# A change to a kernel

A Trainium2 kernel in Tile. Each change is traced through the code before it is run; then its result is given, and at the end why.

## The inputs

From the reference program:

~~~python
D_MODEL = 1024
BATCH = 1
SEQ = 256
DEPTH = 1
ATTN_HEADS = 8
HEAD_DIM = 64
ATTN_W = ATTN_HEADS * HEAD_DIM
MOBA_BLOCK = 256
MOBA_TOPK = 3
Q_CHUNK = 64
POOL_GROUPS = 4
POOL_GROUP_W = 128
POOL_W = POOL_GROUPS * POOL_GROUP_W
POOL_WINDOWS = (2, 4, 8, 16)
NUM_BUCKETS = 32
MAX_DISTANCE = 128
D_FF = 2816
CONV_W = 3
EPS = 1e-6
IN_W = 3 * ATTN_W + POOL_W + 2 * D_MODEL
DEPTH_2 = 2
N_MIXERS = 2
A_Q_HEADS = D_MODEL // HEAD_DIM
A_KV_HEADS = A_Q_HEADS // 4
A_GROUP = A_Q_HEADS // A_KV_HEADS
WINDOW = 128
B_HEADS = D_MODEL // HEAD_DIM
BLOCK = 128
REL_BUCKETS = 32
REL_MAX_DIST = 128
FORGET_BIAS_INIT = 2.0
N_A_LAYERS = (DEPTH_2 + 1) // 2
N_B_LAYERS = DEPTH_2 // 2
A_IN = (A_Q_HEADS + 2 * A_KV_HEADS) * HEAD_DIM
B_IN = 3 * B_HEADS * HEAD_DIM + B_HEADS
_drawn_inputs = setup_inputs
def setup_inputs(seed=0):
    out = dict(first_inputs(seed))
    for name, value in second_inputs(seed + 1).items():
        if name != "x":
            out[name + "_2"] = value
    return out
def setup_inputs(seed=0):
    import zlib
    import numpy as np
    out = dict(_drawn_inputs(seed))
    spreads = {}
    factors = {'ada_b': 3.575,
     'norm1_g': 8.0,
     'q_norm_g': 8.0,
     'k_norm_g': 8.0,
     'rel_bias': 8.0,
     'pool_scale': 8.0,
     'w_branch_attn': 6.409,
     'norm2_g': 8.0,
     'conv_b': 8.0,
     'norm_g_2': 7.436,
     'swa_q_g_2': 8.0,
     'swa_k_g_2': 8.0,
     'swa_sink_2': 64.0,
     'fox_b_f_2': 28.769,
     'fox_q_g_2': 8.0,
     'fox_k_g_2': 8.0}
    for name, (base, spread) in spreads.items():
        noise = np.random.default_rng([zlib.crc32(name.encode()), seed]).standard_normal(out[name].shape)
        drawn = base * np.exp(spread * noise) if base else spread * noise
        out[name] = __import__('jax').numpy.asarray(drawn.astype(out[name].dtype))
    for name, factor in factors.items():
        out[name] = (out[name] * factor).astype(out[name].dtype)
    return out
~~~

## The kernel

This version passes the check below. Parts that the changes do not touch are left out, as marked.

~~~python
from collections import deque
from contextlib import ExitStack
import numpy as np
import concourse.bass as bass
from concourse import mybir
F32 = mybir.dt.float32
F32R = mybir.dt.float32r
AF = mybir.ActivationFunctionType
ALU = mybir.AluOpType
AX = mybir.AxisListType
P = 128
S = 256
D = 1024
KT = 8
# ... lines 15 to 22 left out
_SM = [
    ("c", 8), ("c2", 8), ("adab", 48), ("adab2", 144), ("n1g", 8), ("n2g", 8), ("ng2", 48),
    ("qg", 1), ("kg", 1), ("sqg", 1), ("skg", 1), ("fqg", 1), ("fkg", 1), ("psc", 4),
    ("cw", 132), ("cb", 44), ("sink", 16), ("fb", 1), ("poolw", 512), ("rb", 8), ("rb2", 16),
]
_CS = [("ident", 128), ("flip", 128), ("tri", 256), ("mask", 256), ("inv", 64)]
_OH = 766
def _cols(spec):
    at, out = 0, {}
    for n, w in spec:
        out[n] = (at, at + w)
        at += w
    return out, at
SMC, NSM = _cols(_SM)
CSC, NCS = _cols(_CS)
class K:
    def __init__(self, ctx, tc, a, out):
# ... lines 40 to 50 left out
        self.ps = ep("ps", space=PS)
# ... lines 52 to 55 left out
        self.n_prep = 0
        self.n_unit = 0
        self.used = 0
        self.ready = deque()
        self.side = deque()
        self.pairs = deque()
        self.n_done = 0
# ... lines 63 to 68 stand in the diff
        self.mods = {}
    def add_w(self, src, cols, cuts):
        self.items.append(dict(kind="w", src=src, cols=cols, cuts=cuts))
    def add_ada(self, pair, k, mode):
        self.items.append(dict(kind="ada", src=self.a["ada1" if pair < 3 else "ada2"][pair if pair < 3 else pair - 3, k],
                               cols=2048, pair=pair, k=k, mode=mode))
    def pump(self):
        while self.n_dma < len(self.items) and (self.n_dma < RING or self.items[self.n_dma - RING].get("done")):
            it = self.items[self.n_dma]
            if self.n_dma in self.hooks:
                self.hooks.pop(self.n_dma)()
            t = self.wr.tile([P, 2048], F32, name=f"w{self.n_dma}", tag="w")
# ... lines 81 to 87 stand in the diff
        it = self.items[self.n_prep]
# ... lines 89 to 94 stand in the diff
            self.pump()
            return True
        if self.n_unit >= self.used + UNITS:
            return False
        j = it.setdefault("at", 0)
        lo_c, hi_c = it["cuts"][j], it["cuts"][j + 1]
        n = hi_c - lo_c
        hi = self.sp.tile([P, 1024], F32R, name=f"h{self.n_unit}", tag="uh")
# ... lines 103 to 127 stand in the diff
            self.credit -= 1
            self.side_step()
    def side_step(self):
        while self.side:
            try:
                next(self.side[0])
                return True
# ... lines 135 to 137 left out
    def aux_step(self):
        for g in list(self.aux):
            if next(g, self) is self:
                self.aux.remove(g)
    def flush_side(self):
        while self.aux or self.side:
            self.aux_step()
            self.side_step()
    def soon(self, g):
        if next(g, self) is not self:
            self.aux.append(g)
    def run_deferred(self, now=False):
        todo, self.deferred = self.deferred, []
        for it in todo:
            it[0] -= 1
            if it[0] < 0 or now:
                it[1]()
            else:
                self.deferred.append(it)
    def sm(self, name, j=0, w=1):
        lo = SMC[name][0] + j
        return self.smt[:, lo : lo + w]
    def cs(self, name, lo=0, hi=None):
        b, e = CSC[name]
        return self.cst[:, b + lo : e if hi is None else b + hi]
    def ptile(self, tag, bufs=1, cols=512, name=None):
        return self.ps.tile([P, cols], F32, name=name or tag, tag=tag, bufs=bufs)
    def mm(self):
        t = self.ps.tile([P, 2, 512], F32, name="mm", tag="mm", bufs=2)
        return t[:, :, :S], [t[:, 0, :S], t[:, 1, :S]]
    def mm_wide(self):
        t = self.ps.tile([P, 2, 512], F32, name="mm", tag="mm", bufs=2)
        return t, [t[:, 0, :W1], t[:, 1, :W1]]
    def wtile(self, shape, tag, bufs, dt=F32):
        return self.wk.tile(shape, dt, name=tag, tag=tag, bufs=bufs)
# ... lines 173 to 177 left out
        self.nc.vector.tensor_tensor(lo, src, hi.bitcast(F32), op=ALU.subtract)
    def ada(self, it):
        self.run_deferred(it["k"] == 0)
        nc, p, k = self.nc, it["pair"], it["k"]
        st = self.pair.setdefault(p, dict(acc=False, pe=None, part=False, n=0))
# ... lines 183 to 216 left out
    def ada_done(self, p):
        nc = self.nc
        st = self.pair[p]
# ... lines 220 to 231 left out
        bias = self.sm("adab", p * 16, 16) if p < 3 else self.sm("adab2", (p - 3) * 16, 16)
# ... lines 233 to 254 left out
    def square(self, n):
        nc = self.nc
        sq = self.wtile([P, S], "sq", 3)
# ... lines 258 to 271 left out
    def fresh(self, key):
# ... lines 273 to 276 left out
        self.hs = [(hh[:, n], hl[:, n]) for n in range(KT)]
        b = self.mods[key + ("b",)].unsqueeze(2).broadcast_to([P, KT, 2])
        nc.scalar.copy(hh[:, :, S:], b)
        nc.vector.tensor_tensor(hl[:, :, S:], b, hh[:, :, S:].bitcast(F32), op=ALU.subtract)
    def warm(self):
        self.nc.scalar.activation(self.junk, self.ones[:, :1], AF.Abs_reciprocal_sqrt)
    def rstd(self):
        nc = self.nc
        eps = 1024 * EPS
        ss = self.ptile("S", 2)[:, :S]
        nc.tensor.matmul(ss, self.ones, self.nacc, start=True, stop=True)
        y = self.wtile([P, S], "ny", 1)
        nc.scalar.activation(y, ss, AF.Abs_reciprocal_sqrt, bias=self.eps)
        t = self.wtile([P, S], "nu", 1)
# ... lines 291 to 294 left out
    def norm(self, y, lo=0, hi=KT):
        nc = self.nc
        a, b = self.mods[self.key + ("a",)], self.mods[self.key + ("b",)]
        ts = {}
        for n in range(lo, hi + 1):
            if n < hi:
                ts[n] = self.wtile([P, S], "nt", 3)
                nc.vector.scalar_tensor_tensor(ts[n], self.x[n], a[:, n : n + 1], y, op0=ALU.mult, op1=ALU.mult)
                nc.scalar.activation(self.hs[n][0][:, :S], ts[n], AF.Identity, bias=b[:, n : n + 1])
            if n > lo:
                m = n - 1
                nc.vector.scalar_tensor_tensor(self.hs[m][1][:, :S], ts[m], b[:, m : m + 1], self.hs[m][0][:, :S].bitcast(F32),
                                               op0=ALU.add, op1=ALU.subtract)
        self.h = [(u[:, :S], v[:, :S]) for u, v in self.hs]
    def first(self, i):
        self.run_deferred()
        wide, outs = self.mm_wide()
        if i == 0:
            self.prep(1)
        self.ws(outs, self.hs[:4], stop=False)
        hi, lo, n = self.unit()
# ... lines 316 to 321 stand in the diff
            self.quiet = False
        z = self.wtile([P, 2, S], "qn", 2)
        bw = self.wtile([P, 2], "bw", 2)
        self.nc.vector.tensor_copy(bw, wide[:, :, S])
        self.nc.vector.tensor_tensor(z, wide[:, :, :S], self.y.unsqueeze(1).broadcast_to([P, 2, S]), op=ALU.mult)
        return z, bw
    def ws(self, outs, xs, start=True, stop=True, wide=256, unit=None, base=0, used=1):
        hi, lo, n = unit or self.unit()
        rows = n // wide
        assert rows == len(xs)
        for r in range(rows):
            xh, xl = xs[r]
            for j, o in enumerate(outs):
                c = r * wide + base + j * P
                a, z = start and r == 0, stop and r == rows - 1
                self.nc.tensor.matmul(o, hi[:, c : c + P], xh, start=a, stop=False)
                self.nc.tensor.matmul(o, hi[:, c : c + P], xl, start=False, stop=False)
                self.nc.tensor.matmul(o, lo[:, c : c + P], xh, start=False, stop=z)
            if r == rows - 1:
                self.used += used
            self.tick(stop and r == rows - 1)
    def xs(self, outs, xs, start=True, stop=True):
        hi, lo, n = self.unit()
        rows = n // 256
        for r in range(rows):
            xh, xl = xs[r]
            wh, wl = hi[:, r * 256 : r * 256 + 256], lo[:, r * 256 : r * 256 + 256]
            for j, o in enumerate(outs):
                t = slice(j * P, j * P + P)
# ... lines 351 to 354 left out
            if r == rows - 1:
                self.used += 1
            self.tick(stop and r == rows - 1)
    def proj(self, how):
        self.run_deferred()
        both, outs = self.mm()
        how(outs, self.h[:4], stop=False)
        how(outs, self.h[4:], start=False)
        return both
    def ffn(self, gate, after, conv=False):
# ... lines 365 to 367 left out
        for i in range(FT):
            if i < 2:
                self.soon((self.conv_act if conv else self.act)(i, gh(i), *self.first(i)))
            else:
                self.soon((self.conv_act if conv else self.act)(i, gh(i), self.proj(self.ws)))
        for j in range(4):
            _, outs = self.mm()
            us = [4, 4, 4, 4, 3, 3]
            at = 0
            for n, u in enumerate(us):
                if n % 2 == 0:
                    self.run_deferred()
                xs = [gh(at + q) for q in range(u)]
                at += u
# ... lines 382 to 391 stand in the diff
            nc.scalar.activation(s, z[:, 0], AF.Silu, bias=bw[:, 0:1])
        yield
        if bw is None:
            nc.vector.tensor_tensor(s, s, z[:, 1], op=ALU.mult)
        else:
            nc.vector.scalar_tensor_tensor(s, z[:, 1], bw[:, 1:2], s, op0=ALU.add, op1=ALU.mult)
        yield
        nc.scalar.copy(dst[0], s)
        yield
        nc.vector.tensor_tensor(dst[1], s, dst[0].bitcast(F32), op=ALU.subtract)
    def conv_act(self, i, dst, z, bw=None):
        nc = self.nc
        if bw is not None:
            for j in range(2):
                nc.scalar.activation(z[:, j], z[:, j], AF.Identity, bias=bw[:, j : j + 1])
# ... lines 407 to 413 stand in the diff
        for j in range(2):
            w = self.sm("cw", 3 * (j * FT + i), 3)
            for d in (1, 2):
                nc.vector.scalar_tensor_tensor(ys[j][:, d:], z[:, j, : S - d], w[:, 2 - d : 3 - d], ys[j][:, d:],
                                               op0=ALU.mult, op1=ALU.add)
        yield
        yield
        yield
        s, v = ys
        nc.scalar.activation(s, s, AF.Silu)
        yield
        nc.vector.tensor_tensor(s, s, v, op=ALU.mult)
        yield
        nc.scalar.copy(dst[0], s)
        yield
        nc.vector.tensor_tensor(dst[1], s, dst[0].bitcast(F32), op=ALU.subtract)
    def resid(self, outs, j, gate):
        g = self.mods[gate]
        for i in range(2):
            n = 2 * j + i
            self.nc.vector.scalar_tensor_tensor(self.x[n], outs[i], g[:, n : n + 1], self.x[n], op0=ALU.mult, op1=ALU.add)
    def to_norm(self, key):
        def f(j):
            if j == 0:
                self.fresh(key)
            if j == 1:
                self.warm()
            for n in (2 * j, 2 * j + 1):
                self.square(n)
            for n in (2 * j, 2 * j + 1):
                self.factor(n)
# ... lines 445 to 448 left out
    def qk(self, both, dst, gains, then=None, by="ident"):
        nc = self.nc
        sq = self.wtile([P, 2, 256], "qn", 2)
        nc.scalar.activation(sq, both, AF.Square)
        yield
        r = self.wtile([P, 8], "r8", 2)
        nc.vector.tensor_reduce(r, sq.rearrange("p t (h d) -> p (t h) d", d=64), axis=AX.X, op=ALU.add)
        nc.vector.tensor_scalar(r, r, 64 * EPS, None, op0=ALU.add)
        nc.gpsimd.tensor_tensor(r, r, self.mhalf, op=ALU.pow)
        yield
        yield
        yield
        qn = self.wtile([P, 2, 256], "qn", 2)
        for t in range(2):
            nc.vector.tensor_tensor(qn[:, t].rearrange("p (h d) -> p h d", d=64), both[:, t].rearrange("p (h d) -> p h d", d=64),
                                    r[:, 4 * t : 4 * t + 4].unsqueeze(2).broadcast_to([P, 4, 64]), op=ALU.mult)
        yield
        yield
        yield
        yield
        ps = self.ptile("T")
        for j in range(2):
            for t in range(2):
                nc.tensor.transpose(ps[:, j * 256 + t * P : j * 256 + t * P + P], qn[:, t, j * P : j * P + P], self.cs(by))
        for d, g in zip(dst, gains):
            nc.scalar.activation(d, ps.rearrange("p (j s) -> p j s", j=2), AF.Identity, scale=g)
        if then is not None:
            then()
    def attend(self, pairs):
        self.pairs.extend(pairs)
# ... lines 479 to 504 stand in the diff
            self.side_step()
        while self.aux:
            self.aux_step()
    def scores(self, pr):
        nc = self.nc
        pr["s"] = []
        for i in range(2):
            ps = self.ptile("S", 2)
            nc.tensor.matmul(ps[:, 0:128], pr["qT"][:, 0:128], pr["kz"][i][:, 0:128], start=True, stop=True, skip_group_check=True)
            nc.tensor.matmul(ps[:, 128:384], pr["qT"][:, 128:256], pr["kz"][i], start=True, stop=True, skip_group_check=True)
# ... lines 515 to 527 stand in the diff
            pr["p"].append(p)
            if sink is not None:
                nc.vector.tensor_scalar(st[:, 2, i], st[:, 0, i], self.sm("sink", sink[i]), None, op0=ALU.add)
        for i, p in enumerate(pr["p"]):
            for j, c in enumerate((slice(0, 128), slice(128, 384))):
                nc.scalar.activation(p[:, c], p[:, c], AF.Exp, bias=st[:, 0, i, j : j + 1], scale=-1.0, accum_out=st[:, 1, i, j : j + 1])
        if sink is not None:
            nc.scalar.activation(st[:, 2], st[:, 2], AF.Exp)
    def scale(self, pr):
        nc = self.nc
        st = pr["st"]
        if pr.get("sink") is not None:
            nc.vector.tensor_tensor(st[:, 1], st[:, 1], st[:, 2], op=ALU.add)
        nc.vector.reciprocal(st[:, 1], st[:, 1])
        for i, p in enumerate(pr["p"]):
            nc.vector.tensor_scalar(p[:, 0:128], p[:, 0:128], st[:, 1, i, 0:1], None, op0=ALU.mult)
            nc.vector.tensor_scalar(p[:, 128:384], p[:, 128:384], st[:, 1, i, 1:2], None, op0=ALU.mult)
    def turn(self, pr, i):
        nc = self.nc
        p = pr["p"][i]
        ps = self.ptile("T")
        for j in range(3):
            nc.tensor.transpose(ps[:, j * P : j * P + P], p[:, j * P : j * P + P], self.cs(pr["by"]))
        pt = self.wtile([P, 384], "pt", 2)
        nc.scalar.copy(pt, ps[:, :384])
        pr.setdefault("pt", []).append(pt)
    def values(self, pr):
        nc = self.nc
        o = self.ptile("O")
        for i in range(2):
            nc.tensor.matmul(o[64 * i : 64 * i + 64, 0:256], pr["v"][i][:, 0], pr["pt"][i][:, 0:256],
                             start=True, stop=False, skip_group_check=True)
        for i in range(2):
            nc.tensor.matmul(o[64 * i : 64 * i + 64, 128:256], pr["v"][i][:, 1], pr["pt"][i][:, 256:384],
                             start=False, stop=True, skip_group_check=True)
        self.split(*pr["dst"], o[:, :S])
# ... lines 564 to 566 left out
        ps = self.ptile("T")
# ... lines 568 to 576 left out
    def setup(self):
# ... lines 578 to 598 left out
        for i in range(2):
            t = cp.tile([P, 8, 32], F32, name=f"crep{i}")
            nc.vector.tensor_copy(t, self.cact[:, 8 * i : 8 * i + 8].unsqueeze(2).broadcast_to([P, 8, 32]))
            self.crep.append(t)
        self.nsink = cp.tile([P, 16], F32, name="nsink")
        nc.vector.tensor_scalar(self.nsink, self.sm("sink", 0, 16), -1.0, None, op0=ALU.mult)
        self.kg = {}
        for n in ("kg", "skg", "fkg"):
            t = cp.tile([P, 2], F32, name=f"{n}2")
            nc.vector.memset(t, 0.0)
            for i in range(2):
                q = slice(64 * i, 64 * i + 64)
                nc.vector.tensor_scalar(t[q, i : i + 1], self.sm(n)[q], 8.0, None, op0=ALU.mult)
            self.kg[n] = t
# ... lines 613 to 617 left out
    def biases(self):
        self.scr1 = self.toeplitz(self.sm("rb", 0, 8), 33, self.oh[:, 0:383], "scr1")
        self.scr2 = self.toeplitz(self.sm("rb2", 0, 16), 33, self.oh[:, 383:766], "scr2")
    def block1_mixer(self, key, gate, after):
        nc = self.nc
        ar1 = self.ar.tile([P, 16, S], F32R, name="b1b", tag="ar1")
        at = [(ar1[:, 2 * i], ar1[:, 2 * i + 1]) for i in range(4)]
        pl = [(ar1[:, 8 + 2 * i], ar1[:, 9 + 2 * i]) for i in range(4)]
        ar2 = self.ar.tile([P, 16, S], F32, name="b1c", tag="ar2")
        for g in range(2):
            qT, v = ar2[:, 8 * g : 8 * g + 2], ar2[:, 8 * g + 6 : 8 * g + 8]
            kz = [ar2[:, 8 * g + 2 + 2 * s : 8 * g + 4 + 2 * s] for s in range(2)]
            self.rate = 0.5
            self.soon(self.qk(self.proj(self.xs), [qT], [self.sm("qg")], by="flip"))
            self.soon(self.qk(self.proj(self.xs), kz, [self.kg["kg"][:, s : s + 1] for s in range(2)]))
            if g == 0:
                self.biases()
                ar0 = self.ar.tile([P, 16, S], F32, name="b1a", tag="ar0")
                sga, sgp, bt = ar0[:, 0:8], ar0[:, 8:16], ar0[:, 8:16]
                self.load_bias(bt, self.scr1, 8)
            self.tokens(v)
            pairs = []
            for j in range(2):
                hs = [4 * g + 2 * j + s for s in range(2)]
# ... lines 642 to 651 stand in the diff
            outs = self.proj(self.ws)
            self.soon(self.pool(outs, i, ext, pl))
        self.rate = 1.0
        for i in range(4):
            outs = self.proj(self.ws)
            if i == 0:
                self.flush_side()
            nc.scalar.activation(sga[:, 2 * i : 2 * i + 2], outs, AF.Sigmoid)
        for i in range(4):
            outs = self.proj(self.ws)
            nc.scalar.activation(sgp[:, 2 * i : 2 * i + 2], outs, AF.Sigmoid)
        self.flush_side()
        mt = self.ar.tile([P, 2, 8, S], F32R, name="b1m", tag="ar2")
        m = [(mt[:, 0, i], mt[:, 1, i]) for i in range(8)]
        for ch in range(2):
            for src, gt in ((at, sga), (pl, sgp)):
                for np_ in range(2):
                    self.run_deferred()
                    both, outs = self.mm()
                    self.ws(outs, src)
                    n = slice(ch * 4 + np_ * 2, ch * 4 + np_ * 2 + 2)
                    nc.vector.tensor_tensor(gt[:, n], both, gt[:, n], op=ALU.mult)
                    if gt is sgp:
                        nc.vector.tensor_tensor(sga[:, n], sga[:, n], sgp[:, n], op=ALU.add)
                        self.split(mt[:, 0, n], mt[:, 1, n], sga[:, n])
        self.mix_out(m, gate, after, 0)
    def pool(self, outs, i, ext, pl):
        nc = self.nc
        for j in range(2):
            g = 2 * i + j
            w = POOL_WINDOWS[g]
            pt = self.wtile([P, S], "nt", 3)
            nc.scalar.copy(pt, outs[:, j])
            nc.scalar.copy(ext[0][:, 16:], outs[:, j])
            cur, d = 0, 1
            while d < w:
                nc.vector.tensor_tensor(ext[1 - cur][:, 16:], ext[cur][:, 16:], ext[cur][:, 16 - d : 16 - d + S], op=ALU.add)
                cur, d = 1 - cur, 2 * d
            e = ext[cur]
            z = self.wtile([P, S], "ny", 1)
            nc.vector.scalar_tensor_tensor(z, e[:, 16:], 1.0 / w, pt, op0=ALU.mult, op1=ALU.subtract)
            f = self.wtile([P, 16], "f16", 2)
            nc.vector.tensor_tensor(f, e[:, 16:32], self.cs("inv", 16 * g, 16 * g + 16), op=ALU.mult)
            nc.vector.tensor_tensor(z[:, :16], f, pt[:, :16], op=ALU.subtract)
            yield
            yield
            yield
            ps = self.ptile("T")
            nc.tensor.matmul(ps[:, :S], self.sm("poolw", 128 * g, 128), z, start=True, stop=True)
            t = self.wtile([P, S], "nu", 1)
            nc.scalar.activation(t, ps[:, :S], AF.Identity, scale=self.sm("psc", g))
            self.split(*pl[g], t)
            yield
    def tokens(self, v):
        self.nc.scalar.copy(v, self.proj(self.xs))
    def turned(self, i, then):
        nc = self.nc
        z, bw = self.first(i)
        def rest():
            for j in range(2):
                nc.scalar.activation(z[:, j], z[:, j], AF.Identity, bias=bw[:, j : j + 1])
            yield
            yield
            ps = self.ptile("T").rearrange("p (t c) -> p t c", t=2)
            for j in range(2):
                for t in range(2):
                    nc.tensor.transpose(ps[:, t, j * P : j * P + P], z[:, j, t * P : t * P + P], self.cs("ident"))
            yield from then(ps)
        self.soon(rest())
    def keep(self, v):
        def f(ps):
            self.nc.scalar.copy(v, ps)
            yield
# ... lines 725 to 755 stand in the diff
        ar1 = self.ar.tile([P, 16, S], F32R, name="swaa", tag="ar1")
        at = [(ar1[:, 2 * i], ar1[:, 2 * i + 1]) for i in range(8)]
        ar2 = self.ar.tile([P, 16, S], F32, name="swac", tag="ar2")
# ... lines 759 to 768 stand in the diff
                kv = [2 * (i // 2) + s for s in range(2)]
# ... lines 770 to 779 stand in the diff
        x = self.wtile([P, S], "ny", 1)[:16]
        nc.scalar.activation(x, o[:16], AF.Identity, bias=self.sm("fb")[:16])
        e = self.wtile([P, S], "nu", 1)[:16]
        nc.vector.scalar_tensor_tensor(e, x, -1.0, x, op0=ALU.mult, op1=ALU.max)
        nc.scalar.activation(e, e, AF.Exp, scale=-1.0)
        nc.scalar.activation(e, e, AF.Ln, bias=self.ones[:16, :1])
        yield
        nc.vector.scalar_tensor_tensor(x, x, 0.0, e, op0=ALU.min, op1=ALU.subtract)
        yield
        ps = self.ptile("T")
        for t in range(2):
            nc.tensor.transpose(ps[:, 16 * t : 16 * t + 16], x[:, t * P : t * P + P], self.cs("ident", 0, 16)[:16])
        lf = self.wtile([P, 2, 16], "lf", 1)
        nc.vector.tensor_copy(lf, ps[:, :32].rearrange("p (t h) -> p t h", t=2))
        yield
        tri = self.cs("tri")
        ps = self.ptile("T")
        nc.tensor.matmul(ps[:16, :S], lf[:, 0], tri, start=True, stop=False, skip_group_check=True)
        nc.tensor.matmul(ps[:16, P:S], lf[:, 1], tri[:, :P], start=False, stop=True, skip_group_check=True)
        nf = self.wtile([P, S], "nt", 3)[:16]
        nc.vector.tensor_scalar(nf, ps[:16, :S], -1.0, None, op0=ALU.mult)
        scr = self.dr.tile([16, S], F32, name="scrf")
        nc.gpsimd.dma_start(scr, nf)
        s = scr[:]
        nc.gpsimd.dma_start(fb, bass.AP(tensor=s.tensor, offset=s.offset, ap=[[0, P], [S, 16], [1, S]]))
        yield
        ps = self.ptile("T")
        nc.tensor.matmul(ps[:, 0:16], tri[:, :P], lf[:, 0], start=True, stop=True, skip_group_check=True)
# ... lines 808 to 816 stand in the diff
        return d[:, 0:128], d[:, 128:384]
    def fox_mixer(self, gate, after):
        fb = self.ar.tile([P, 16, S], F32, name="foxb", tag="ar0")
        ar1 = self.ar.tile([P, 16, S], F32R, name="foxa", tag="ar1")
        at = [(ar1[:, 2 * i], ar1[:, 2 * i + 1]) for i in range(8)]
        ar2 = self.ar.tile([P, 16, S], F32, name="foxc", tag="ar2")
        fq = self.wtile([P, 2, 16], "fq", 1)
        self.rate, self.n_done = 0.5, 0
        for g in range(4):
            b = 8 * (g % 2)
            qT, v = ar2[:, b : b + 2], ar2[:, b + 6 : b + 8]
            kz = [ar2[:, b + 2 + 2 * s : b + 4 + 2 * s] for s in range(2)]
            pairs = []
            for j in range(2):
                hs = [4 * g + 2 * j + s for s in range(2)]
# ... lines 832 to 851 stand in the diff
    def up(t):
        return [(t[i], 2048, FULL) for i in range(FT)]
    def down(t):
        return [(t[j, :, lo * 256 : hi * 256], (hi - lo) * 256, [0, (hi - lo) * 128, (hi - lo) * 256])
                for j in range(4) for lo, hi in ((0, 8), (8, 16), (16, 22))]
# ... lines 857 to 869 stand in the diff
        (up(a["w13"][2]) + down(a["w2"][2]), [(6, 4, 20, "ve"), (9, 22, 32, "ve")]),
        (fox[:2] + [(a["fox_f"], 1024, [0, 1024])] + fox[2:] + out(a["fox_out"]), []),
        (up(a["w13"][3]) + down(a["w2"][3]), []),
    ]
    todo = deque((p, q) for p in range(1, 12) for q in range(8))
    for q in range(8):
        k.add_ada(0, q, "pe")
    for ws, parts in phases:
        at = {}
        for n, lo, hi, mode in parts:
            for r in range(n):
                at.setdefault(lo + int(r * (hi - lo) / n), []).append(mode)
        for c, w in enumerate(ws):
            for mode in at.get(c, []):
                k.add_ada(*todo.popleft(), mode)
            k.add_w(*w)
    assert not todo
    its = k.items
    for i, it in enumerate(its):
        if it["kind"] == "ada":
            nx = its[i + 1] if i + 1 < len(its) else {}
            it["last"] = not (nx.get("kind") == "ada" and nx["mode"] == it["mode"] and nx["pair"] == it["pair"])
def body(tc, a, out, stop=99):
    with ExitStack() as ctx:
        k = K(ctx, tc, a, out)
        stream(k, a)
# ... lines 896 to 898 left out
        N1, N2 = ("one", 0), ("one", 1)
        k.prep_one()
# ... lines 901 to 904 left out
        for _ in range(7):
            k.prep_one()
        k.prep(4)
        k.fresh(N1)
        k.norm(y)
# ... lines 910 to 932 left out
def _bucket(dist):
    n = np.maximum(dist, 0)
    nf = np.maximum(n, 1).astype(np.float32)
    large = 16 + (np.log(nf / np.float32(16)) / np.float32(np.log(8.0)) * np.float32(16)).astype(np.int32)
    return np.where(n < 16, n, np.minimum(large, 31))
def _lay(i):
    f = lambda n: np.asarray(i[n])
    vec = lambda v: v.reshape(-1, P).T
    rep = lambda v: np.tile(v.reshape(-1), 2).reshape(P, 1)
    def cols(w):
        r, n = w.shape
        return np.ascontiguousarray(w.reshape(r // P, P, n // 256, 256).transpose(2, 1, 0, 3)).reshape(n // 256, P, r * 2)
# ... lines 945 to 952 stand in the diff
        return np.ascontiguousarray(w.reshape(4, P, 2, 2, 256).transpose(2, 1, 3, 0, 4)).reshape(2, P, 2048)
    def ada(w):
        v = w.shape[1] // D
        return w.reshape(8, P, v // 2, 2, 8, 4, 32).transpose(2, 0, 1, 5, 3, 4, 6)
    a = {}
    a["x"] = np.ascontiguousarray(f("x")[0].T.reshape(KT, P, S).transpose(1, 0, 2))
    a["ada1"] = np.ascontiguousarray(ada(f("ada_w")[0])).reshape(3, 8, P, 2048)
    w = f("ada_w_2")
    a["ada2"] = np.ascontiguousarray(ada(np.concatenate([w[0], w[1]], axis=1))).reshape(9, 8, P, 2048)
    w = f("w_in")[0]
    order = [w[:, 512 * s + 256 * g : 512 * s + 256 * g + 256] for g in range(2) for s in range(3)]
    a["w_in"] = cols(np.concatenate(order + [w[:, 1536:]], axis=1))
    a["wba"], a["wbp"] = branch(f("w_branch_attn")[0]), branch(f("w_branch_pool")[0])
    a["w_out"] = out(f("w_out")[0])
    a["w_up"], a["w_down"] = up(f("w_up")[0]), cols(f("w_down")[0])
    w = f("ffn_w13_2")
    a["w13"] = np.stack([up(w[l, j]) for l in range(2) for j in range(2)])
    w = f("ffn_w2_2")
    a["w2"] = np.stack([cols(w[l, j]) for l in range(2) for j in range(2)])
# ... lines 972 to 984 stand in the diff
        lo, hi = SMC[n]
        sm[: v.shape[0], lo:hi] = v
    put("c", vec(f("c")[0]))
    put("c2", vec(f("c_2")[0]))
    put("adab", vec(f("ada_b")[0]))
    put("adab2", vec(f("ada_b_2").reshape(-1)))
# ... lines 991 to 993 left out
    for n, s in (("qg", "q_norm_g"), ("kg", "k_norm_g"), ("sqg", "swa_q_g_2"), ("skg", "swa_k_g_2"), ("fqg", "fox_q_g_2"), ("fkg", "fox_k_g_2")):
# ... lines 995 to 998 left out
    put("sink", np.broadcast_to(f("swa_sink_2")[0], (P, 16)))
    put("fb", f("fox_b_f_2")[0].reshape(16, 1))
    put("poolw", f("pool_w")[0].transpose(1, 0, 2).reshape(P, 512))
    for n, s in (("rb", "rel_bias"), ("rb2", "rel_bias_2")):
        put(n, np.concatenate([f(s), np.ones((1, f(s).shape[1]), np.float32)]))
    a["small"] = sm
    cs = np.zeros((P, NCS), np.float32)
    t = np.arange(S)
    dist = np.arange(P)[:, None] + P - t[None, :]
    inv = np.concatenate([1.0 / np.minimum(np.arange(16) + 1, w) for w in POOL_WINDOWS])
    for n, v in (("ident", np.eye(P)), ("flip", np.eye(P)[::-1]), ("tri", np.arange(P)[:, None] <= t[None, :]), ("mask", np.where(dist >= 0, 0.0, NEG)),
                 ("inv", np.broadcast_to(inv, (P, 64)))):
        lo, hi = CSC[n]
        cs[:, lo:hi] = v
    a["consts"] = cs
    dist = 255 - np.arange(383)
    oh = np.zeros((33, 2, 383), np.float32)
    for m, ok in enumerate((dist >= 0, (dist >= 0) & (dist < P))):
        oh[:32, m] = (np.arange(32)[:, None] == _bucket(dist)[None, :]) & ok[None, :]
        oh[32, m] = np.where(ok, 0.0, NEG)
# ... lines 1019 to 1032 left out
~~~

## The check

Each version is built for the chip and then run in the instruction-level simulator with its race detector on. The run must end, and the outputs must be finite and agree with the reference within bounds. A version can fail by a data race, a semaphore race, a deadlock, NaN or inf, wrong values, a read of memory that it has not written, or a refusal by the build. The simulator fills memory that was never written with NaN and refuses most reads of bytes that still belong to an earlier tile. Tile gives a tile its slot at its first write; tiles of one tag take their slots in the order in which the code first writes them, while other ready work may be reordered; a deadlock over slots is found when the kernel is built.

## Change 1, to the kernel above

~~~diff
--- before.py
+++ after.py
@@ -63,6 +63,7 @@
         self.aux = []
         self.deferred = []
         self.credit = 0.0
+        self.lows = []
         self.quiet = False
         self.rate = 1.0
         self.pair = {}
@@ -81,7 +82,7 @@
             self.nc.sync.dma_start(t[:, : it["cols"]], it["src"])
             it["tile"] = t
             self.n_dma += 1
-    def prep_one(self):
+    def prep_one(self, force=False):
         if self.n_prep >= len(self.items):
             return False
         self.pump()
@@ -89,6 +90,8 @@
         if "tile" not in it:
             return False
         if it["kind"] == "ada":
+            if it["k"] == 0 and self.deferred and not force:
+                return False
             self.ada(it)
             it["done"] = True
             self.n_prep += 1
@@ -103,25 +106,32 @@
         lo = self.sp.tile([P, 1024], F32R, name=f"l{self.n_unit}", tag="ul")
         src = it["tile"][:, lo_c:hi_c]
         self.nc.scalar.copy(hi[:, :n], src)
-        self.nc.vector.tensor_tensor(lo[:, :n], src, hi[:, :n].bitcast(F32), op=ALU.subtract)
+        self.lows.append((lo[:, :n], src, hi[:, :n], it if j + 2 == len(it["cuts"]) else {}))
         self.ready.append((hi, lo, n))
         self.n_unit += 1
         it["at"] = j + 1
         if j + 2 == len(it["cuts"]):
-            it["done"] = True
             self.n_prep += 1
         self.pump()
         return True
+    def low_halves(self):
+        todo, self.lows = self.lows, []
+        for lo, src, hi, it in todo:
+            self.nc.vector.tensor_tensor(lo, src, hi.bitcast(F32), op=ALU.subtract)
+            it["done"] = True
     def prep(self, n=1):
         while n and self.prep_one():
             n -= 1
     def unit(self):
         while not self.ready:
-            assert self.prep_one(), "the stream stands still"
+            assert self.prep_one(True), "the stream stands still"
+        if len(self.ready) == 1:
+            self.low_halves()
         return self.ready.popleft()
     def tick(self, last=False):
         self.aux_step()
         if not (last or self.quiet):
+            self.low_halves()
             self.prep_one()
         self.credit = self.credit + self.rate if self.side else 0.0
         while self.credit >= 1:
@@ -316,6 +326,7 @@
         self.ws(outs, self.hs[4:6], start=False, stop=False, unit=(hi[:, :512], lo[:, :512], 512), used=0)
         if i == 0:
             self.y = self.rstd()
+            self.prep(1)
         self.ws(outs, self.hs[6:], start=False, unit=(hi[:, 512:], lo[:, 512:], 512))
         if i == 1:
             self.norm(self.y)
@@ -382,10 +393,13 @@
                 if n < 5:
                     self.ws(outs, xs, start=n == 0, stop=False)
                 else:
-                    self.finish(outs, xs, j, gate, after)
+                    self.quiet = j == 3
+                    self.ws(outs, xs, start=False)
+                    self.resid(outs, j, gate)
+                    after(j)
     def act(self, i, dst, z, bw=None):
         nc = self.nc
-        s = self.wtile([P, 384], "p", 4)[:, :S]
+        s = self.wtile([P, 384], "p", 6)[:, :S]
         if bw is None:
             nc.scalar.activation(s, z[:, 0], AF.Silu)
         else:
@@ -407,7 +421,7 @@
         ys = []
         for j in range(2):
             u = j * FT + i
-            y = self.wtile([P, 384], "p", 4)[:, :S]
+            y = self.wtile([P, 384], "p", 6)[:, :S]
             nc.scalar.activation(y, z[:, j], AF.Identity, bias=self.sm("cb", u), scale=self.sm("cw", 3 * u + 2))
             ys.append(y)
         yield
@@ -479,26 +493,28 @@
         if not self.side:
             self.side.append(self.heads())
     def heads(self):
-        prev = None
-        while self.pairs or prev:
+        one = two = None
+        while self.pairs or one or two:
             pr = self.pairs.popleft() if self.pairs else None
             if pr is not None:
                 self.scores(pr)
-            if prev is not None:
-                self.scale(prev)
-            yield
+            if one is not None:
+                self.scale(one)
+            if pr is not None or one is not None:
+                yield
             if pr is not None:
                 self.soften(pr)
-            if prev is not None:
-                self.turn(prev, 0)
-            yield
-            if prev is not None:
-                self.turn(prev, 1)
+            if two is not None:
+                self.turn(two, 0)
+            if pr is not None or two is not None:
                 yield
-                self.values(prev)
+            if two is not None:
+                self.turn(two, 1)
+                yield
+                self.values(two)
                 self.n_done += 1
                 yield
-            prev = pr
+            one, two = pr, one
     def need(self, n):
         while self.n_done < n:
             self.aux_step()
@@ -515,13 +531,13 @@
             pr["s"].append(ps)
     def soften(self, pr):
         nc = self.nc
-        st = self.wtile([P, 3, 2, 2], "st", 3)
+        st = self.wtile([P, 3, 2, 2], "st", 4)
         pr["st"], pr["p"] = st, []
         sink = pr.get("sink")
         for i in range(2):
             ps = pr["s"][i]
-            b0, b1 = pr["bias"][i]()
-            p = self.wtile([P, 384], "p", 4)
+            p = self.wtile([P, 384], "p", 6)
+            b0, b1 = pr["bias"][i](p)
             init = 3e38 if sink is None else self.nsink[:, sink[i] : sink[i] + 1]
             nc.vector.tensor_tensor_reduce(p[:, 0:128], ps[:, 0:128], b0, -1.0, init, ALU.add, ALU.min, st[:, 0, i, 0:1])
             nc.vector.tensor_tensor_reduce(p[:, 128:384], ps[:, 128:384], b1, -1.0, init, ALU.add, ALU.min, st[:, 0, i, 1:2])
@@ -642,10 +658,10 @@
                 pairs.append(dict(
                     qT=qT[:, j], kz=[kz[s][:, j] for s in range(2)],
                     v=[v[:, :, (2 * j + s) * 64 : (2 * j + s) * 64 + 64] for s in range(2)],
-                    bias=[lambda h=h: (bt[:, h, 128:256], bt[:, h, 0:256]) for h in hs],
+                    bias=[lambda p, h=h: (bt[:, h, 128:256], bt[:, h, 0:256]) for h in hs],
                     dst=at[2 * g + j], by="flip"))
             self.attend(pairs)
-        ext = [self.wtile([P, 384], "d", 2)[:, : 16 + S] for i in range(2)]
+        ext = [self.wtile([P, 16 + S], "sq", 3) for i in range(2)]
         for e in ext:
             nc.vector.memset(e[:, :16], 0.0)
         for i in range(2):
@@ -725,31 +741,27 @@
         return f
     def mix_out(self, at, gate, after, late=8):
         self.rate = 1.0
-        self.run_deferred()
-        outs = []
-        for i in range(2):
-            outs.append(self.mm()[1])
+        outs = {}
+        for j in (2, 3, 0, 1):
+            self.run_deferred()
+            outs[j] = self.mm()[1]
             self.need(min(late, 3))
-            self.ws(outs[i], at[0:3], stop=False)
+            self.ws(outs[j], at[0:3], stop=False)
             self.need(min(late, 6))
-            self.ws(outs[i], at[3:6], start=False, stop=False)
+            self.ws(outs[j], at[3:6], start=False, stop=j > 1)
+            if j > 1:
+                self.resid(outs[j], j, gate)
         self.flush_side()
-        hi, lo, n = self.unit()
-        for i in range(2):
-            c = slice(512 * i, 512 * i + 512)
-            self.ws(outs[i], at[6:], start=False, unit=(hi[:, c], lo[:, c], 512), used=i)
-            self.resid(outs[i], i, gate)
-            after(i)
-        for j in (2, 3):
-            self.run_deferred()
-            _, o = self.mm()
-            self.ws(o, at[:4], stop=False)
-            self.finish(o, at[4:], j, gate, after)
-    def finish(self, outs, xs, j, gate, after):
-        self.quiet = j == 3
-        self.ws(outs, xs, start=False)
-        self.resid(outs, j, gate)
-        after(j)
+        for j in range(4):
+            if j % 2 == 0:
+                hi, lo, n = self.unit()
+            if j > 1:
+                outs[j] = self.mm()[1]
+            c = slice(512 * (j % 2), 512 * (j % 2) + 512)
+            self.quiet = j == 3
+            self.ws(outs[j], at[6:], start=j > 1, unit=(hi[:, c], lo[:, c], 512), used=j % 2)
+            self.resid(outs[j], j, gate)
+            after(j)
     def swa_mixer(self, gate, after):
         bt = self.ar.tile([P, 16, S], F32, name="swab", tag="ar0")
         self.load_bias(bt, self.scr2, 16)
@@ -759,10 +771,9 @@
         kz = [ar2[:, 2 * s : 2 * s + 2] for s in range(2)]
         v = ar2[:, 4:6]
         self.rate, self.n_done = 1.15, 0
-        self.turned(0, self.keep(v))
-        self.turned(1, lambda ps: self.qk(ps, kz, [self.kg["skg"][:, s : s + 1] for s in range(2)]))
+        self.turned(0, lambda ps: self.qk(ps, kz, [self.kg["skg"][:, s : s + 1] for s in range(2)]))
         for i in range(4):
-            qT = ar2[:, 6 + 2 * (i % 2) : 8 + 2 * (i % 2)]
+            qT = ar2[:, 6 + 2 * (i % 3) : 8 + 2 * (i % 3)]
             pairs = []
             for j in range(2):
                 hs = [8 * (i // 2) + 4 * s + 2 * (i % 2) + j for s in range(2)]
@@ -770,10 +781,14 @@
                 pairs.append(dict(
                     qT=qT[:, j], kz=[kz[s][:, i // 2] for s in range(2)],
                     v=[v[:, :, u * 64 : u * 64 + 64] for u in kv],
-                    bias=[lambda h=h: (bt[:, h, 128:256], bt[:, h, 0:256]) for h in hs],
+                    bias=[lambda p, h=h: (bt[:, h, 128:256], bt[:, h, 0:256]) for h in hs],
                     sink=hs, dst=at[2 * i + j], by="flip"))
-            self.soon(self.qk(self.proj(self.xs), [qT], [self.sm("sqg")], by="flip",
-                              then=lambda pairs=pairs: self.attend(pairs)))
+            norm = lambda ps, qT=qT, pairs=pairs: self.qk(ps, [qT], [self.sm("sqg")], by="flip", then=lambda: self.attend(pairs))
+            if i == 0:
+                self.turned(1, norm)
+                self.tokens(v)
+            else:
+                self.soon(norm(self.proj(self.xs)))
         self.mix_out(at, gate, after)
     def fox_gates(self, o, fb, fq):
         nc = self.nc
@@ -808,9 +823,8 @@
         nc.tensor.matmul(ps[:, 16:32], self.ones, lf[:, 0], start=True, stop=False, skip_group_check=True)
         nc.tensor.matmul(ps[:, 16:32], tri[:, :P], lf[:, 1], start=False, stop=True, skip_group_check=True)
         nc.vector.tensor_copy(fq, ps[:, :32].rearrange("p (t h) -> p t h", t=2))
-    def fox_bias(self, h, fb, fq):
-        nc = self.nc
-        d = self.wtile([P, 384], "d", 2)
+    def fox_bias(self, d, h, fb, fq):
+        nc = self.nc
         mask = self.cs("mask")
         nc.vector.scalar_tensor_tensor(d[:, 0:128], fb[:, h, 0:128], fq[:, 0, h : h + 1], mask[:, 128:256], op0=ALU.add, op1=ALU.add)
         nc.vector.scalar_tensor_tensor(d[:, 128:384], fb[:, h], fq[:, 1, h : h + 1], mask, op0=ALU.add, op1=ALU.add)
@@ -832,20 +846,22 @@
                 pairs.append(dict(
                     qT=qT[:, j], kz=[kz[s][:, j] for s in range(2)],
                     v=[v[:, :, (2 * j + s) * 64 : (2 * j + s) * 64 + 64] for s in range(2)],
-                    bias=[lambda h=h: self.fox_bias(h, fb, fq) for h in hs],
+                    bias=[lambda p, h=h: self.fox_bias(p, h, fb, fq) for h in hs],
                     dst=at[2 * g + j], by="ident"))
+            norms = [lambda ps, qT=qT: self.qk(ps, [qT], [self.sm("fqg")]),
+                     lambda ps, kz=kz, pairs=pairs: self.qk(ps, kz, [self.kg["fkg"][:, s : s + 1] for s in range(2)],
+                                                            then=lambda: self.attend(pairs))]
             if g == 0:
-                self.turned(0, self.keep(v))
-                self.turned(1, lambda ps: self.qk(ps, [qT], [self.sm("fqg")]))
+                for i in range(2):
+                    self.turned(i, norms[i])
                 self.run_deferred()
                 o = self.mm()[1][0]
                 self.ws([o], self.h, wide=P)
                 self.soon(self.fox_gates(o, fb, fq))
             else:
-                self.tokens(v)
-                self.soon(self.qk(self.proj(self.xs), [qT], [self.sm("fqg")]))
-            self.soon(self.qk(self.proj(self.xs), kz, [self.kg["fkg"][:, s : s + 1] for s in range(2)],
-                              then=lambda pairs=pairs: self.attend(pairs)))
+                for f in norms:
+                    self.soon(f(self.proj(self.xs)))
+            self.tokens(v)
         self.mix_out(at, gate, after)
 FULL = [0, 1024, 2048]
 def stream(k, a):
@@ -857,13 +873,12 @@
     def whole(t, n):
         return [(t[i], 2048, FULL) for i in range(n)]
     def out(t):
-        first = [(t[0][:, c : c + 1536], 1536, [0, 768, 1536]) for c in (0, 1536)] + [(t[0][:, 3072:], 1024, [0, 1024])]
-        return first + [(t[1][:, c : c + 2048], 2048, FULL) for c in (0, 2048)]
+        return [(t[:, c : c + 1536], 1536, [0, 768, 1536]) for c in range(0, 6144, 1536)] + [(t[:, 6144:], 2048, FULL)]
     br = [(a[n][c], 2048, FULL) for c in range(2) for n in ("wba", "wbp")]
     fox = whole(a["fox_in"], 12)
     phases = [
         (whole(a["w_in"], 16) + br + out(a["w_out"]), [(16, 6, 22, "ve")]),
-        (up(a["w_up"]) + down(a["w_down"]), [(8, 3, 19, "pe"), (9, 22, 32, "ve")]),
+        (up(a["w_up"]) + down(a["w_down"]), [(8, 3, 19, "pe"), (9, 24, 33, "ve")]),
         (up(a["w13"][0]) + down(a["w2"][0]), [(8, 4, 20, "ve"), (9, 22, 32, "ve")]),
         (whole(a["swa_in"], 6) + out(a["swa_out"]), [(6, 3, 9, "pe")]),
         (up(a["w13"][1]) + down(a["w2"][1]), [(8, 4, 20, "ve"), (9, 22, 32, "ve")]),
@@ -945,8 +960,7 @@
     def out(w):
         a = w.reshape(8, P, 4, 256)
         c = lambda j, lo, hi: a[lo:hi, :, j].transpose(1, 0, 2).reshape(P, -1)
-        first = [c(0, 0, 6), c(1, 0, 6), c(0, 6, 8), c(1, 6, 8)]
-        return np.stack([np.concatenate(first, 1), np.concatenate([c(2, 0, 8), c(3, 0, 8)], 1)])
+        return np.concatenate([c(j, 0, 6) for j in (2, 3, 0, 1)] + [c(j, 6, 8) for j in range(4)], axis=1)
     def up(w):
         return np.ascontiguousarray(w.reshape(8, P, 2, FT, P).transpose(3, 1, 0, 2, 4)).reshape(FT, P, 2048)
     def branch(w):
@@ -972,13 +986,13 @@
     heads = [8 * (q // 2) + 4 * s + 2 * (q % 2) + j for q in range(4) for j in range(2) for s in range(2)]
     w = f("swa_w_in_2")[0]
     q = w[:, :D].reshape(D, 16, 64)[:, heads].reshape(D, D)
-    a["swa_in"] = cols(np.concatenate([w[:, D + 256 :], w[:, D : D + 256], q], axis=1))
+    a["swa_in"] = cols(np.concatenate([w[:, D : D + 256], q[:, :256], w[:, D + 256 :], q[:, 256:]], axis=1))
     a["swa_out"] = out(f("swa_w_out_2")[0].reshape(16, 64, D)[heads].reshape(D, D))
     w = f("fox_w_in_2")[0]
     a["fox_f"] = np.zeros((P, 8, P), np.float32)
     a["fox_f"][:, :, :16] = w[:, 3 * D :].reshape(8, P, 16).transpose(1, 0, 2)
     a["fox_f"] = a["fox_f"].reshape(P, 1024)
-    a["fox_in"] = cols(np.concatenate([w[:, D * s + 256 * g : D * s + 256 * g + 256] for g in range(4) for s in (2, 0, 1)], axis=1))
+    a["fox_in"] = cols(np.concatenate([w[:, D * s + 256 * g : D * s + 256 * g + 256] for g in range(4) for s in range(3)], axis=1))
     a["fox_out"] = out(f("fox_w_out_2")[0])
     sm = np.zeros((P, NSM), np.float32)
     def put(n, v):
~~~

### Trace

1. Hunks in order, no judgement.
- `__init__`: new list `self.lows`.
- `prep_one`: a `force` argument; an ada item with k == 0 waits while `deferred` is non-empty.
- `prep_one`: the VectorE subtract that writes `lo` (tag `ul`) becomes an entry in `lows`; `low_halves` issues it and sets `done`. `unit` and `tick` call `low_halves`.
- `first`: an extra `prep(1)` at i == 0.
- ffn, `act`, `conv_act`: `finish` inlined; tag `p` goes from 4 to 6 slots.
- `heads`: three-stage pipeline. `soften`: tag `st` from 3 to 4, and bias lambdas take `p`.
- block1: `ext` moves to tag `sq` with 272 columns; tag `d` disappears.
- `mix_out`: order 2, 3, 0, 1 over rows 0 to 5, then the last two rows of all four.
- swa: k first, q second, v third; `qT` rotates over three. `fox_bias` writes into `p`. fox: q, k, v order.
- `stream.out`, `_lay.out`, `swa_in`, `fox_in`: matching layouts and one ada placement.

2. `prep_one` and `unit`: who writes `lo` before the first matmul that reads it? Previously the subtract was issued beside the ScalarE copy. Now `self.lows.append((lo[:, :n], src, hi[:, :n], ...))` issues nothing, and `self.ready.append((hi, lo, n))` publishes the unit at once. The only flushes are `if len(self.ready) == 1: self.low_halves()` in `unit`, and `low_halves()` in an ordinary `tick`.

3. Steady state. A tick flushes all of `lows` and then prepares at most one unit, so the one unwritten low half belongs to the newest entry of `ready`. With `ready` at 3, `unit` pops the oldest, already flushed. With `ready` at 1 the newest is popped, and it is flushed first. That invariant holds only while at most one unit is prepared between flushes.

4. First trips in `body`. `stream` puts eight ada items in front (`for q in range(8): k.add_ada(0, q, "pe")`). One printed `k.prep_one()` and the loop of seven consume them. In phase 0 the ada part begins at c = 6, so items 8 and 9 are `w_in` weights with cuts `[0, 1024, 2048]`.
Next is `k.prep(4)`, which is `while n and self.prep_one(): n -= 1`, with no flush inside.
- Trip 1: unit 0, `lows` 1, `ready` 1.
- Trip 2: unit 1, `lows` 2, `ready` 2; item 8 is exhausted.
- Trip 3: unit 2, 3 and 3.
- Trip 4: unit 3, 4 and 4.
UNITS is left out. The guard `self.n_unit >= self.used + UNITS` with `used` 0 could cut this short; any UNITS of at least 2 leaves two or more units in both lists. The call asks for four.

5. Does anything flush before the first consumption? `fresh` (lines 273-276 left out) and `norm` follow; the printed `norm` issues only VectorE and ScalarE work on `hs`. No unchanged line can name `low_halves`, since it is new; only a `tick` or `unit` could reach it. Lines 910-932 of `body` are left out, but the first printed consumer is `self.proj(self.xs)` in `block1_mixer`. `proj` runs `run_deferred`, takes an `mm` tile and enters `xs`, whose first act is `hi, lo, n = self.unit()`.
In `unit`, `while not self.ready` is false and `len(self.ready) == 1` is false at 4. The call pops unit 0, whose subtract is still in `lows`.

6. `xs`, r = 0: `wh, wl = hi[:, 0:256], lo[:, 0:256]`, and the matmuls come next (lines 351-354 left out; `wl` has no other purpose). Only afterwards comes `self.tick(...)`, whose `low_halves` issues the write of unit 0's `lo`. So the first matmuls on the low half precede the first write of that tile in program order.
Could the scheduler move the write ahead? Dependencies follow the traced order, so the later write is a write after a read, not the producer. The tile has no slot before its first write. This is a read of memory never written, on every schedule.

7. Another place with the same shape: `first(0)` calls `prep(1)` after earlier ticks, then `self.ws`, which calls `unit`. If a tick left one unflushed unit and `prep(1)` adds a second, `ready` may be 2 with both unflushed. It depends on UNITS and comes later.

8. The deferred `done`. The final unit of an item carries `it` and earlier ones carry `{}`, so `done` is set once the last low half has been issued. `pump` can then reuse the weight slot after all its readers are traced. This closes.

9. Ada gate: `unit` calls `prep_one(True)`, so the assertion cannot fire merely because a deferred entry blocks k == 0. Closed by `not force`.

10. `mix_out` layout. `_lay.out` concatenates four blocks of 6 × 256 = 1536 columns and four of 512, total 8192; `stream.out` cuts 6144 plus 2048. A 1536 item gives two units of 768, three rows each, matching `at[0:3]` and `at[3:6]`. The tail gives two units of 1024, each split into two 512 halves and counted once by `used=j % 2`.
The `mm` tag has two slots: outs 2 and 3 are read by `resid` before outs 0 and 1 need slots, and the later `mm()` at j = 2 and 3 follows the `resid` of outs 0 and 1. Columns 2 and 3 get two additions of the same gate, which is linear. Order closes.

11. `heads` slots. Three pairs overlap: the newest softens while `one` has been scaled and `two` is being turned, two `p` tiles each, 6 in all. `st` at 4 covers it. Space: `p` adds 2 × 1536 = 3072 bytes and `d` removes 3072; `st` adds 64 and `sq` at most 3 × 64 = 192. Small.

12. `fox_bias(p, ...)` writes `d = p`, then `tensor_tensor_reduce` has `p` as output and its own slice as input, elementwise at the same address. VectorE's read-after-write needs a semaphore per the Trainium skill's VectorE page, and Tile emits it from the tracked access. Closes.

13. fox timing at g = 0. `turned(1, ...)` needs ten advances to reach `attend`; the eight ticks of `ws([o], ...)` supply eight, so `attend` comes at tick 2 of `tokens`. At rate 0.5, `scores` runs near tick 3 and `soften` near tick 5; the gates write `fb` at tick 3 and `fq` at tick 4. `v` is copied after tick 8, before `values`. Tight but ordered.

14. swa layout: `w[:, D : D + 256], q[:, :256], w[:, D + 256 :], q[:, 256:]` matches k, q0, v, then q1 to q3. `qT` reaches slice 12 of 16 at i % 3 = 2. Closes.

15. Weighing. The later reorderings hold. The fault met first is `k.prep(4)` followed by a `unit` that flushes only at length 1: the first projection reads `lo` tiles not yet written. The remaining doubt is a hidden tick in `body` or a tiny UNITS. The forecast is a failure by a read of unwritten memory.

Verdict before the run: it reads memory that it has not written, or goes out of bounds (chance of passing: 14 in 100).

### Result

The version read memory that it had not written, or went out of bounds.

~~~text
RuntimeError: Attempt to read data for sbuf tensor l0_222 (id: 52) accessed memory that's uninitialized
~~~

## Trying a fix

Steps 4 to 6 found it: `l0` is the tile that `prep_one` names for unit 0, whose subtract waits in `lows` while `xs` reads it. The repair must flush whenever the popped unit is among the unwritten ones; one condition in `unit` also covers step 7's `prep(1)` in `first`.

~~~diff
--- before.py
+++ after.py
@@ -126,5 +126,5 @@
         while not self.ready:
             assert self.prep_one(True), "the stream stands still"
-        if len(self.ready) == 1:
+        if len(self.lows) >= len(self.ready):
             self.low_halves()
         return self.ready.popleft()
~~~

The entries of `lows` belong to the newest units of `ready`, so the oldest is unwritten exactly when `lows` is at least as long. The new test flushes then, before the pop, and an empty `ready` implies an empty `lows`, so `done` cannot block the stream. No tile or byte is added. The remaining risk is a fault hidden so far in the new mixer orders or shared tags; steps 10 to 14 found their counts sound, so passing is likely. Chance of passing: 82 in 100.

The patched version passed the check.

The run confirms that a flush chosen by counting pending writes removes the unwritten read; the patched version was not run on a chip. The patch cures the fault by tracing the real subtract before the pop. It adds no flush where the popped unit is already written, and it keeps the deferral otherwise. It gives up the delay only at a pop whose own low half is pending, where all pending subtracts are then issued together. No other printed place needs mending, since `self.ready.popleft()` stands only in `unit`.

## Why change 1 failed

A producer must be traced before its reader: Tile takes dependencies from the order in which the code issues the work, so a write issued later is ordered behind the read and no schedule can help. The rule comes from that tracked order and from the check's refusal of unwritten memory. Before change 1, the subtract stood beside `self.nc.scalar.copy(hi[:, :n], src)`, ahead of `self.ready.append((hi, lo, n))`.

A chip would multiply by whatever bytes lie in the slot, so its results would be harmed too (not run).

The trace in hindsight. Steps 4 to 6 decided it. Step 7 does not say which `prep(1)` it means. It holds for the older one at the start of `first`, since `self.ws(outs, self.hs[:4], stop=False)` follows it and calls `unit`. The added one is followed by a `ws` that passes `unit=(hi[:, 512:], lo[:, 512:], 512)`, so `unit or self.unit()` does not call `unit` there, and the next call comes in `first(1)`. That does not make it safe under the old test: in the printed lines `quiet`, set by `self.quiet = j == 3`, is cleared only near the end of `first(1)`, so no tick in between flushes, and a later pop could also meet a pending unit, depending on UNITS. The patched version tests at every pop, so neither place can hand out a pending unit.

Steps 4 to 6 rested on left-out lines: UNITS, the rest of `fresh`, the matmuls in `xs` and part of `body`. The failing run settles the doubt about a hidden flush or a tiny UNITS, since unit 0 was read unwritten. It does not give the value of UNITS. The pass of the patched version bears out the other reorderings and slot counts under this check, as steps 10 to 14 expected.

To carry over. When a change defers a tile's write but still queues the tile for its reader, follow every path that fills the queue, start-up prefill included, and check that the write of each tile has been issued before the tile is handed to its reader. Queue length alone does not show this when several writes can be pending.
